# A change to a kernel

A Trainium2 kernel in raw Bass. Each change is traced through the code before it is run; then its result is given, and at the end why.

## The inputs

From the reference program:

~~~python
D_MODEL = 1024
BATCH = 1
SEQ = 256
DEPTH = 2
HEAD_DIM = 64
SWA_Q_HEADS = 8
SWA_KV_HEADS = 2
SWA_G = SWA_Q_HEADS // SWA_KV_HEADS
DSA_Q_HEADS = 8
DSA_KV_HEADS = 1
DSA_G = DSA_Q_HEADS // DSA_KV_HEADS
IDX_HEADS = 8
IDX_DIM = 32
TOPK_MAX = 256
WINDOW = 128
BLOCK = 128
ROPE_THETA = 10000.0
PLE_DIM = 256
MIX_WIDTH = (SWA_Q_HEADS + DSA_Q_HEADS) * HEAD_DIM
D_FF = -(-(8 * D_MODEL) // (3 * 256)) * 256
DN_ALPHA = (2 * DEPTH) ** 0.25
DN_BETA = (8 * DEPTH) ** -0.25
LN_EPS = 1e-5
NEG = -1e30
IN_SIZES = (SWA_Q_HEADS * HEAD_DIM, SWA_KV_HEADS * HEAD_DIM, SWA_KV_HEADS * HEAD_DIM,
            DSA_Q_HEADS * HEAD_DIM, DSA_KV_HEADS * HEAD_DIM, DSA_KV_HEADS * HEAD_DIM,
            IDX_HEADS * IDX_DIM, IDX_DIM, IDX_HEADS)
IN_COLS = sum(IN_SIZES)
MEM_LEN = 256
MLA_HEADS = 8
MLA_NOPE = 64
MLA_ROPE = 32
MLA_V = 64
MLA_Q_RANK = 384
MLA_KV_RANK = 256
ROPE_BASE = 10000.0
NSA_HEADS = 8
NSA_KV_HEADS = 2
NSA_GROUP = NSA_HEADS // NSA_KV_HEADS
NSA_DH = 64
def setup_inputs(seed=0):
    out = dict(first_inputs(seed))
    for name, value in second_inputs(seed + 1).items():
        if name != "x":
            out[name + "_2"] = value
    return out
def setup_inputs(seed=0):
    import zlib
    import numpy as np
    out = dict(_drawn_inputs(seed))
    spreads = {}
    factors = {'attn_sinks': 8.0,
     'idx_k_g': 7.342,
     'idx_k_b': 8.0,
     'ln_in_g_2': 2.711,
     'ln_mem_g_2': 8.0,
     'ln_mem_b_2': 5.586,
     'mla_cq_g_2': 8.0,
     'mla_ckv_g_2': 8.0,
     'nsa_pe_k_2': 8.0,
     'nsa_w1_k_2': 3.11,
     'nsa_b1_k_2': 8.0,
     'nsa_w2_k_2': 3.294,
     'nsa_pe_v_2': 8.0,
     'nsa_b1_v_2': 8.0,
     'ffn_conv_b_2': 6.466}
    for name, (base, spread) in spreads.items():
        noise = np.random.default_rng([zlib.crc32(name.encode()), seed]).standard_normal(out[name].shape)
        drawn = base * np.exp(spread * noise) if base else spread * noise
        out[name] = __import__('jax').numpy.asarray(drawn.astype(out[name].dtype))
    for name, factor in factors.items():
        out[name] = (out[name] * factor).astype(out[name].dtype)
    return out
~~~

## The kernel

This version passes the check below. Parts that the changes do not touch are left out, as marked.

~~~python
from contextlib import ExitStack
import math
import numpy as np
import concourse.bass as bass
from concourse import mybir
F32 = mybir.dt.float32
F32R = mybir.dt.float32r
I32 = mybir.dt.int32
ALU = mybir.AluOpType
ACT = mybir.ActivationFunctionType
AX = mybir.AxisListType
P = 128
S = 256
NT = S // P
D = 1024
KD = D // P
L = 2
TC = 256
FF = 2816
FS = FF // TC
H = 8
DH = 64
# ... lines 23 to 25 left out
MASKED = -1e31
NEG = -1e30
TAKEN = -3e38
TOPK = min(256, S // 4)
LOWEST = -3.4e38
QA, KA, VA, QB, KB, VB, QI, KI, WI, IN1 = 0, 512, 640, 768, 1280, 1344, 1408, 1664, 1696, 1704
IN1_GROUPS = ((KB, IN1), (QB, KB), (QA, 512), (512, QB))
CQ, CKV, KR, NQ, KC, KSL, VSL, KWN, VWN, GL, IN2 = 0, 384, 640, 672, 1184, 1440, 1568, 1696, 1824, 1952, 1976
IN2_GROUPS = ((0, 512), (512, 1024), (1024, 1536), (1536, IN2))
QR, KVR = 384, 256
XR = 2 * NT
# ... lines 37 to 43 stand in the diff
HI_STEPS = {1: (7, 8, 9), 2: (10, 11, 13)}
LO_STEPS = {1: (8, 9, 10), 2: (12, 13, 14)}
XQ_HALF = (20, 30)
# ... lines 47 to 49 left out
NL = 5
NW = 3
SWA, DSA, SLC, WIN, MLA = "swa", "dsa", "slc", "win", "mla"
def constants():
# ... lines 54 to 56 left out
    causal = np.where(diag, MASKED, 0.0)
# ... lines 58 to 108 left out
        tiles.append(((2, "kv", lm, k), rows(w["xa_wkv_2"][lm])[:, :, k * TC:(k + 1) * TC]))
# ... lines 110 to 117 left out
        by_groups(1, "pg", l, rows(w["w_pg"][l]), halves)
# ... lines 119 to 157 left out
    both = [(q, t) for q in range(head, n - tail) for t in range(NT)]
# ... lines 159 to 167 left out
    for _, _, _, t in units:
        for _ in range(2):
# ... lines 170 to 177 left out
def build(nc, w, c, out):
    tiles, ti, geo = plan_tiles(w)
# ... lines 180 to 211 left out
    def memory_slot(block, l, step):
        if step not in slots[block]:
            return None
        return FIRST_HALF[block, l] + slots[block].index(step)
# ... lines 216 to 220 left out
    with ExitStack() as ctx:
        def sb(name, shape, dt=F32):
            return ctx.enter_context(nc.sbuf_tensor(name, [P] + shape, dt))
        def sem(name):
            return ctx.enter_context(nc.semaphore(name))
        with nc.sbuf_tensor("raw", [P, NL, 2048], F32) as raw:
# ... lines 227 to 230 left out
        with nc.sbuf_tensor("sy", [P, 2, 2048], F32) as sy:
# ... lines 232 to 236 left out
        r1 = sb("r1", [4096])
        r2 = sb("r2", [4608])
        with nc.sbuf_tensor("r3r", [P, 4096], F32R) as r3r:
# ... lines 240 to 244 left out
        with nc.sbuf_tensor("cblocks", [P, 2560], F32) as cblocks:
# ... lines 246 to 248 left out
        causal = sb("causal", [S])
# ... lines 250 to 253 left out
        cos64 = sb("cos64", [NT, 64])
        sin64 = sb("sin64", [NT, 64])
# ... lines 256 to 266 left out
        wi_s = sb("wi_s", [NT, H])
        top8 = sb("top8", [8])
# ... lines 269 to 273 left out
        memT = sb("memT", [KD, S])
# ... lines 275 to 293 left out
        psw = ctx.enter_context(nc.psum_tensor("psw", [P, 4, 512], F32))
        psa = ctx.enter_context(nc.psum_tensor("psa", [P, 4, 512], F32))
# ... lines 296 to 301 left out
        tile_done = sem("tile_done")
# ... lines 303 to 329 left out
        proj_ready = sem("proj_ready")
        ki_var = sem("ki_var")
# ... lines 332 to 343 stand in the diff
        mix_hi = sem("mix_hi")
        mix_ready = sem("mix_ready")
# ... lines 346 to 387 left out
        kv_part = sem("kv_part")
        kv_staged = sem("kv_staged")
# ... lines 390 to 406 left out
        iscore = r3[:, 13 * S:13 * S + NT * S].rearrange("p (t k) -> p t k", t=NT)
        dmask = r2[:, NT * 13 * P:NT * 13 * P + NT * S].rearrange("p (t k) -> p t k", t=NT)
        memory = xraw[:].rearrange("p (t d) -> p t d", t=NT)
        gb2 = r3[:, 0:2 * D].rearrange("p (i d) -> p i d", i=2)
        soft = sy[:].rearrange("p b (h k) -> p b h k", h=H)
# ... lines 412 to 418 stand in the diff
        between_stage = pt[:, 3, :].rearrange("p (b c) -> p b c", b=2)
        stage = [r1[:, 3584:4096].rearrange("p (b c) -> p b c", b=2), gb[:, 1, 512:1024].rearrange("p (b c) -> p b c", b=2)]
# ... lines 421 to 454 left out
        def place(buf, i):
# ... lines 456 to 461 left out
        def tile_view(buf, i):
            return tile_flat(buf, i).rearrange("p (k c) -> p k c", k=tiles[i][1].shape[1])
        def loaded(i):
            if i in extra:
                return extra_loaded, 16 * (extra_use[i] + 1)
            return tile_loaded[seq[i] % NL], 16 * (seq[i] // NL + 1)
        def bank2(ps, b):
            return ps[:, b, :].rearrange("p (t c) -> p t c", t=2)
# ... lines 470 to 475 left out
        def bci(ap, n):
            return ap.unsqueeze(2).broadcast_to([P, ap.shape[1], n])
        norms = {}
        def add_norm(key, g, b, place=gb):
# ... lines 480 to 543 left out
        for l in range(L):
# ... lines 545 to 547 left out
            for i, kv in enumerate("kv"):
                add_param(0, b1_row(l, i), w[f"nsa_b1_{kv}_2"][l])
                add_param(0, pe_row(l, i), w[f"nsa_pe_{kv}_2"][l].rearrange("c d -> (c d)"))
# ... lines 551 to 557 stand in the diff
        def _(sp):
            for j, vec in enumerate((w["ln_in_g"], w["ln_in_b"])):
                sp.dma_start(gb_row[:, j, :], vec.rearrange("(o d) -> o d", o=1)).then_inc(gb_loaded, 16)
            sp.dma_start(xtok[:, 0, :], w["x"][0, 0:P, :]).then_inc(x_loaded[0], 16)
            sp.dma_start(ident[:], c["ident"]).then_inc(ident_loaded, 16)
            def load_gb(key):
# ... lines 564 to 566 left out
                elif x["n"]:
                    sp.wait_ge(x_ready, XR * max(z["n"] + 1 for z in norms.values() if z["place"] is gb and z["n"] < x["n"]))
                sp.dma_start(x["place"][:, 0, :], x["g"].partition_broadcast(P)).then_inc(gb_loaded, 16)
                sp.dma_start(x["place"][:, 1, :], x["b"].partition_broadcast(P)).then_inc(gb_loaded, 16)
# ... lines 571 to 605 left out
                sp.dma_start(tile_view("raw", i), tiles[i][1]).then_inc(loaded(i)[0], 16)
# ... lines 607 to 620 left out
        def _(pe):
# ... lines 622 to 637 left out
            def token_stage(block, name, l, n, ready, head, tail, free=lambda g, t: None, before={}):
                for q, t in passes(n, head, tail):
                    if (q, t) in before:
                        before[(q, t)]()
                    key = (block, name, l, q)
                    g, k0, whole = geo[key]
                    wh, wl = take(key)
                    kt, cols = wh.shape[1], wh.shape[2]
                    if k0 == 0:
                        free(g, t)
                    tok = slice(t * P, (t + 1) * P)
                    for kk in range(kt):
                        k = k0 + kk
                        turns_ready(ready, t, k)
                        ins = product(token_bank(g, t)[:, 0:cols], xhi[:, k, tok], xlo[:, k, tok], wh[:, kk, :],
                                      wl[:, kk, :], k == 0, k == KD - 1)
                    if t == 1:
                        ins.then_inc(tile_done, 1)
                    elif whole:
                        ins.then_inc(part_done, 1)
# ... lines 658 to 677 left out
            def by_features_wide(key, bank0, free, ready=None):
                wh, wl = take(key)
                for ch in range(TC // P):
                    bank = psw[:, bank0 + ch, :]
# ... lines 682 to 693 left out
            def by_features_by_token(keys, ready, read, turns):
# ... lines 695 to 706 left out
                for i, key in enumerate(keys):
# ... lines 708 to 716 left out
                    ins.then_inc(tile_done, 1)
            def norm_turns(key, t, src=xtok, staged=None):
                for b in range(2):
                    if staged is not None:
                        pe.wait_ge(kv_staged, staged + b + 1)
                    pe.wait_ge(x_ready, XR * norms[key]["n"] + 2 * t + b + 1)
                    for kk in range(4):
                        k = 4 * b + kk
                        ins = pe.transpose(turned_bank(t, b)[:, kk, :], src[:, t, k * P:(k + 1) * P], ident[:])
                    ins.then_inc(mem_turned if key[1] == "mem" else act_turned, 1)
# ... lines 727 to 733 left out
            def memory_half(n, out=psa[:, 3, 0:TC]):
                key, half = (2, "kv", n // 16, n // 2 % 8), n % 2
                pe.wait_ge(*loaded(ti[key]))
                weight, piece = tile_view("raw", ti[key]), slice(half * P, (half + 1) * P)
                for k in range(KD):
                    if key[3] < 4:
                        ins = pe.matmul(out, weight[:, k, piece], memT[:, k, :], start=k == 0, stop=k == KD - 1)
# ... lines 741 to 746 stand in the diff
            def attention(block, l, qT, kT, v, first_values=lambda t: None, filler=lambda step: None):
                first = 2 * unit0(block, l)
                count = 2 * sum(1 for x in units if x[0] == block and x[1] == l)
                for i in range(first, first + count + 3):
                    if i < first + count:
                        u, hf = divmod(i, 2)
                        kind, t = units[u][2:]
                        nk = (t + 1) * P
                        if i >= 2:
                            pe.wait_ge(smax_done, i - 1)
                        for b in range(2):
                            for a in range(2):
                                h = a * 4 + hf * 2 + b
                                ins = pe.matmul(psw[:, 2 * (i % 2) + a, b * S:b * S + nk],
                                                qT(kind, h, t), kT(kind, h, nk), start=True, stop=True)
# ... lines 762 to 772 stand in the diff
                        n = i - 3
                        u, hf = divmod(n, 2)
# ... lines 775 to 808 left out
            def ffn(block, l, f0, norm_key, behind_up=lambda: None, first_free=lambda bank: None, turns=None):
# ... lines 810 to 820 left out
                for s in range(FS):
# ... lines 822 to 840 left out
                    for j in down_steps(s):
# ... lines 842 to 844 left out
                        ins.then_inc(tile_done, 1)
                for t in range(NT):
                    for half in range(2):
                        ins = down(FS - 2, t, half)
                    if t == 1:
                        ins.then_inc(tile_done, 1)
                    for half in range(2):
                        ins = down(FS - 1, t, half)
                        ins.then_inc(tile_done if t == 1 and half == 1 else part_done, 1)
# ... lines 854 to 863 left out
            for l in range(L):
                x_in = (1, "in", 0) if l == 0 else (1, "2", l - 1)
                pe.wait_ge(p_ready, l + 1)
                pe.wait_ge(*loaded(ti[(1, "pp", l, 0)]))
                weight = tile_view("raw", ti[(1, "pp", l, 0)])
                for t in range(NT):
                    if t and l:
                        norm_turns(x_in, 0)
                    for half in range(2):
                        for kk in range(2):
                            tok = slice(t * P, (t + 1) * P)
                            col = slice(half * 512, (half + 1) * 512)
                            ins = pe.matmul(psw[:, 2 * t + half, :], pT[l][:, kk, tok], weight[:, kk, col],
# ... lines 877 to 885 stand in the diff
                    nk = (t + 1) * P
                    for h in range(H):
                        pr = slice(32 * (h % 4), 32 * (h % 4) + 32)
                        ins = pe.matmul(psa[:, h % 4, (h // 4) * S:(h // 4) * S + nk],
                                        headT[pr, 10 + h // 4, t * P:(t + 1) * P], headT[pr, 12, 0:nk],
                                        start=True, stop=True)
                    ins.then_inc(iscores_done, 1)
# ... lines 893 to 905 left out
                def first_heads():
                    if l == 0:
                        pe.wait_ge(mem_ready, KD)
                    pe.wait_ge(qki_roped, NT * (l + 1))
                    head_turns(0)
                    head_turns(1)
# ... lines 912 to 917 stand in the diff
                    else:
                        pe.wait_ge(proj_ready, 8 * l + 2 * (g - 2) + t + 1)
# ... lines 920 to 950 stand in the diff
                def gate_read(bank):
                    pe.wait_ge(pg_exp, 4 * l + (1, 3, 2, 4)[bank])
# ... lines 953 to 956 left out
            for l in range(L):
# ... lines 958 to 961 left out
                def second_turns():
# ... lines 963 to 965 left out
                    if l == 0:
                        pe.wait_ge(kv_staged, BORDER_HALF + 2)
# ... lines 968 to 986 left out
                for q in range(5):
# ... lines 988 to 993 left out
                    for kk in range(2):
                        for t in range(NT):
                            if q < 2:
                                src = nqp[:, t, (2 * q + kk) * P:(2 * q + kk + 1) * P]
                            elif q == 2:
                                c0 = (KSL, KWN)[kk]
                                src = proj2[:, t, c0:c0 + P]
                            else:
                                src = kdup[:, t, 2 * (q - 3) + kk, :, :].rearrange("p e d -> p (e d)")
# ... lines 1003 to 1028 left out
                    w1 = tile_view("raw", ti[key])
# ... lines 1030 to 1149 left out
        def _(act):
# ... lines 1151 to 1164 left out
            def turned_hi(key, t, hi=xhi):
                for b in range(2):
                    act.wait_ge(act_turned, 4 * turn[key] + 2 * t + b + 1)
                    nc.scalar.activation(hi[:, 4 * b:4 * b + 4, t * P:(t + 1) * P], turned_bank(t, b),
                                         ACT.Copy).then_inc(act_hi, 1)
            def mixed_hi(key):
                for b in range(4):
                    act.wait_ge(act_turned, 4 * turn[key] + b + 1)
                    nc.scalar.activation(xhi[:, 2 * b:2 * b + 2, :], bank2(psa, b), ACT.Copy).then_inc(act_hi, 1)
            def evict(block, name, l, n, head, copy, before={}, behind={}):
                for q, t in passes(n, head, 0):
                    key = (block, name, l, q)
                    g, _, whole = geo[key]
                    if (q, t) in before:
                        before[(q, t)]()
                    if whole:
                        if t == 0:
                            act.wait_ge(part_done, part[(block, name, l, g)])
                        else:
                            act.wait_ge(tile_done, ti[key] + 1)
# ... lines 1185 to 1201 left out
            def ffn_low(block, l, s, i):
                act.wait_ge(tile_done, ti[(block, "gu"[i], l, s)] + 1)
                nc.scalar.activation(low_part[:, i], psw[:, 2 * i:2 * i + 2, S:2 * S], ACT.Copy).then_inc(low_out, 1)
# ... lines 1205 to 1211 stand in the diff
                    act.wait_ge(kv_part, n // 2 + 1)
# ... lines 1213 to 1218 stand in the diff
                first = 2 * unit0(block, l)
                count = 2 * sum(1 for x in units if x[0] == block and x[1] == l)
                for i in range(first, first + count + 3):
                    if i - 3 >= first and i % 2 == 0:
                        kind, t = units[(i - 3) // 2][2:]
                        if kind != SLC:
                            j = mix_part(kind, t)
                            act.wait_ge(pv_done, i - 2)
# ... lines 1227 to 1232 stand in the diff
                        nk = (t + 1) * P
                        act.wait_ge(smax_done, i + 1)
# ... lines 1235 to 1238 left out
                        for b in range(2):
                            for a in range(2):
                                h = a * 4 + hf * 2 + b
                                ins = nc.scalar.activation(soft[:, u % 2, h, 0:nk], soft[:, u % 2, h, 0:nk], ACT.Exp,
                                                           bias=nmx[:, u % 2, h:h + 1], scale=1.0,
# ... lines 1244 to 1252 stand in the diff
                            act.wait_ge(pt_done, m + 1)
                            if m >= 4:
                                owner = max(x for x in range(len(chunk0) - 1) if chunk0[x] <= m - 4)
                                act.wait_ge(pv_done, owner + 1)
                            nc.scalar.activation(pt[:, m % 4, :], psa[:, m % 2, :], ACT.Copy).then_inc(pt_ready, 1)
                    if i - first in HI_STEPS[block]:
                        serve(memory_key(block, l, HI_STEPS[block].index(i - first)))
            for dst, src in angle_dmas:
                act.dma_start(dst, src).then_inc(angles_loaded, 16)
            for j in range(2):
                for half in range(2):
                    act.wait_ge(gb_spread, 2 * j + half + 1)
                    nc.scalar.activation(gb[:, j, half * 512:(half + 1) * 512], (psa if j == 0 else psw)[:, 2 + half, :],
                                         ACT.Copy).then_inc(gb_ready, 1)
# ... lines 1267 to 1271 left out
            for l in range(L):
                x_in = (1, "in", 0) if l == 0 else (1, "2", l - 1)
                for t in range(NT):
                    for half in range(2):
                        if t and half:
                            act.wait_ge(tile_done, ti[(1, "pp", l, 0)] + 1)
                        else:
                            act.wait_ge(pp_part, 3 * l + 2 * t + half + 1)
                        nc.scalar.activation(ple[:, t, half * 512:(half + 1) * 512], psw[:, 2 * t + half, :],
                                             ACT.Copy).then_inc(pp_ready, 1)
# ... lines 1282 to 1289 left out
                def heads_out(q):
                    act.wait_ge(heads_turned, 8 * l + q + 1)
# ... lines 1292 to 1305 stand in the diff
                        act.wait_ge(params_turned, 1)
                        for j, n in enumerate(param_rows):
                            ins = nc.scalar.activation(pcol[:, j, 0:n], psa[:, 2 + j // 4, (j % 4) * P:(j % 4) * P + n],
                                                       ACT.Copy)
                        ins.then_inc(params_ready, 1)
                def memory_out():
                    if l == 0:
                        act.wait_ge(params_ready, 1)
                        act.wait_ge(mem_turned, 2 * NT)
                        for k in range(KD):
                            nc.scalar.activation(memT[:, k, :].rearrange("p (t s) -> p t s", t=NT),
                                                 psa[:, k // 4:4:2, (k % 4) * P:(k % 4) * P + P], ACT.Identity,
                                                 bias=pcol[:, 0, mem_row + KD + k:mem_row + KD + k + 1],
                                                 scale=pcol[:, 0, mem_row + k:mem_row + k + 1]).then_inc(mem_ready, 1)
# ... lines 1320 to 1333 stand in the diff
                def gate_exp_out(g, t):
                    nc.scalar.activation(egate[:, 2 * g + t, :], token_bank(g, t), ACT.Exp,
                                         scale=-1.0).then_inc(pg_exp, 1)
                evict(1, "pg", l, 4, 3, gate_exp_out, {(1, 0): lambda: turned_hi((1, "1", l), 1)})
# ... lines 1338 to 1354 left out
            for l in range(L):
# ... lines 1356 to 1394 left out
                for t in range(NT):
                    kv = psw[:, 2 * t:2 * t + 2, :].rearrange("p b (h c) -> p (b h) c", h=4)
# ... lines 1397 to 1488 left out
        def _(dve):
# ... lines 1490 to 1541 left out
            def rope(x, cos, sin, t1, t2, writes):
                nh, wd = x.shape[1], x.shape[2]
                hw = wd // 2
                v.tensor_tensor(t1, x, bc(cos, nh), ALU.mult)
                v.tensor_tensor(t2[:, :, 0:hw], x[:, :, hw:wd], bc(sin[:, 0:hw], nh), ALU.mult)
                v.tensor_tensor(t2[:, :, hw:wd], x[:, :, 0:hw], bc(sin[:, hw:wd], nh), ALU.mult)
                dve.drain()
                for o, sel in writes:
                    ins = v.tensor_tensor(o, sel(t1), sel(t2), ALU.add)
                return ins
# ... lines 1552 to 1676 left out
            def angles():
# ... lines 1678 to 1694 left out
                for j in range(2):
                    src = angs[:, 0, :]
                    for cc in (c1, c2, c3):
                        v.scalar_tensor_tensor(out=angs[:, 4 + j, :], in0=angs[:, 1 + j, :], scalar=-cc, in1=src,
                                               op0=ALU.mult, op1=ALU.add)
                        src = angs[:, 4 + j, :]
# ... lines 1701 to 1727 left out
            for l in range(L):
                serve((1, "pp", l, 0))
                if l == 0:
# ... lines 1731 to 1739 left out
                    for t in range(NT):
                        v.tensor_scalar(vare[:, t:t + 1], meanvar[:, t, 1:2], LN_EPS, None, ALU.add).then_inc(ln_var, 1)
                    for t in range(NT):
                        scaled[0] += 1
                        dve.wait_ge(ln_rstd, scaled[0])
                        for half in range(2):
# ... lines 1746 to 1762 stand in the diff
                    if q < 6:
                        serve((1, "in", l, q))
                    if q == 1:
                        if l == 0:
                            dve.wait_ge(consts_loaded, 16 * n_const_dmas)
                        dve.wait_ge(proj_ready, 8 * l + 2)
# ... lines 1769 to 1774 left out
                        v.tensor_scalar(vare[:, 0:NT], meanvar[:, :, 1], LN_EPS, None, ALU.add).then_inc(ki_var, 1)
# ... lines 1776 to 1786 left out
                    if q == 2:
                        for t in range(NT):
                            x = proj1[:, t, QI:QI + 288].rearrange("p (h d) -> p h d", h=9)
                            a = t1[:, 0:288].rearrange("p (h d) -> p h d", h=9)
                            b = t2[:, 0:288].rearrange("p (h d) -> p h d", h=9)
                            rope(x, cos32[:, t, :], sin32[:, t, :], a, b, [
                                (roped[:, t, 10 * P:12 * P].rearrange("p (h d) -> p h d", h=8), lambda z: z[:, 0:8, :]),
                                (roped[:, t, 12 * P:13 * P].rearrange("p (h d) -> p h d", h=4),
# ... lines 1795 to 1801 stand in the diff
                            x = proj1[:, t, QB:QB + 576].rearrange("p (h d) -> p h d", h=9)
                            a = t1[:, 0:576].rearrange("p (h d) -> p h d", h=9)
                            b = t2[:, 0:576].rearrange("p (h d) -> p h d", h=9)
                            rope(x, cos64[:, t, :], sin64[:, t, :], a, b, [
                                (roped[:, t, 5 * P:9 * P].rearrange("p (r a d) -> p a r d", a=2, d=DH),
                                 lambda z: z[:, 0:8, :].rearrange("p (a r) d -> p a r d", a=2)),
                                (roped[:, t, 9 * P:10 * P].rearrange("p (h d) -> p h d", h=2),
                                 lambda z: z[:, 8:9, :].broadcast_to([P, 2, DH]))]).then_inc(qkb_roped, 1)
# ... lines 1810 to 1840 stand in the diff
                sc = DH ** -0.5
                attention(1, l, mask, {SWA: sc, DSA: sc}, top)
                residual_norm(1, "o", l, (1, "1", l), False, (1, "pg", l, 0))
# ... lines 1844 to 1855 left out
                for s in range(FS + 1):
                    f = FS * l + s
                    if s < FS:
# ... lines 1859 to 1866 left out
                        if s >= 3:
                            dve.wait_ge(tile_done, ti[(1, "d", l, s - 3)] + 1)
# ... lines 1869 to 1891 left out
            for l in range(L):
                for k in range(8):
                    serve((2, "in", l, k))
                    if k == 3:
                        dve.wait_ge(proj2_ready, 8 * l + 4)
                        for j, (c0, n) in enumerate(((CQ, QR), (CKV, KVR))):
                            for t in range(NT):
                                src = proj2[:, t, c0:c0 + n]
# ... lines 1900 to 2068 left out
        def _(pool):
# ... lines 2070 to 2077 left out
            def attention(block, l):
                first = 2 * unit0(block, l)
                count = 2 * sum(1 for x in units if x[0] == block and x[1] == l)
                for i in range(first, first + count):
                    u, hf = divmod(i, 2)
                    nk = (units[u][3] + 1) * P
# ... lines 2084 to 2092 left out
            for l in range(L):
                pool.wait_ge(ki_var, l + 1)
                g.tensor_tensor(rstd[:, 0:NT], vare[:, 0:NT], mhalf[:, 0:NT], ALU.pow).then_inc(ki_rstd, 1)
                t1 = pt[:, 1:3, :].rearrange("p a b -> p (a b)")[:, 0:640].rearrange("p (h d) -> p h d", h=10)
                t2 = pt[:, 2:4, :].rearrange("p a b -> p (a b)")[:, 384:1024].rearrange("p (h d) -> p h d", h=10)
                x = proj1[:, 0, QA:QA + 640].rearrange("p (h d) -> p h d", h=10)
                for h0, h1 in ((0, H), (H, H + 2)):
                    pool.wait_ge(proj_ready, 8 * l + (5 if h0 == 0 else 7))
                    n, hs = h1 - h0, slice(h0, h1)
                    g.tensor_tensor(t1[:, hs], x[:, hs], bc(cos64[:, 0, :], n), ALU.mult)
                    g.tensor_tensor(t2[:, hs, 0:32], x[:, hs, 32:64], bc(sin64[:, 0, 0:32], n), ALU.mult)
                    g.tensor_tensor(t2[:, hs, 32:64], x[:, hs, 0:32], bc(sin64[:, 0, 32:64], n), ALU.mult)
                    pool.drain()
# ... lines 2106 to 2115 stand in the diff
                    for _ in range(2 if l == L - 1 else 1):
                        norm_scale([t])
# ... lines 2118 to 2157 left out
~~~

## The check

Each version is built for the chip and then run in the instruction-level simulator with its race detector on. The run must end, and the outputs must be finite and agree with the reference within bounds. A version can fail by a data race, a semaphore race, a deadlock, NaN or inf, wrong values, a read of memory that it has not written, or a refusal by the build. The simulator fills memory that was never written with NaN and refuses most reads of bytes that still belong to an earlier tile.

## Change 1, to the kernel above

~~~diff
--- before.py
+++ after.py
@@ -37,7 +37,11 @@
 NC = 15
 MD = 96
 KVW = 160
-SLOTS1 = (1, 2, 3, 5, 7, 9)
+SLOTS1 = (1, 2, 4, 6, 8, 10)
+PIECES1 = (-1, 1, 1, 2, 3, 4, 5, 6, 7, 8, 9, 10)
+PIECE_BANKS = (3, 2, 3, 3, 3, 3)
+TOP_FIRST = (0, 3, 5)
+TOP_STEPS = {0: (0, 5, 6), 1: (0, 6, 8), 2: (1, 0, 2), 3: (1, 2, 4), 4: (1, 4, 6), 5: (1, 6, 8)}
 SLOTS2 = (0, 3, 5, 9, 11, 13)
 FIRST_HALF = {(1, 0): 0, (1, 1): 6, (2, 0): 14, (2, 1): 24}
 BORDER_HALF = 12
@@ -332,12 +336,13 @@
         ki_rstd = sem("ki_rstd")
         qki_roped = sem("qki_roped")
         qkb_roped = sem("qkb_roped")
+        qa_roped = [sem(f"qa_roped{t}") for t in range(NT)]
         qka_roped = [sem(f"qka_roped{t}") for t in range(NT)]
         heads_turned = sem("heads_turned")
         heads_ready = sem("heads_ready")
         iscores_done = sem("iscores_done")
         relu_done = sem("relu_done")
-        icomb_done = sem("icomb_done")
+        isum_ready = sem("isum_ready")
         scores_done = sem("scores_done")
         smax_done = sem("smax_done")
         exp_done = sem("exp_done")
@@ -412,7 +417,7 @@
         proj1 = r1[:, 0:NT * IN1].rearrange("p (t c) -> p t c", t=NT)
         roped = r2[:, 0:NT * 13 * P].rearrange("p (t c) -> p t c", t=NT)
         headT = r3[:, 0:13 * S].rearrange("p (b s) -> p b s", b=13)
-        relu = sy[:, 1, :].rearrange("p (h k) -> p h k", h=H)
+        relus = [sy[:, 1, :].rearrange("p (h k) -> p h k", h=H), cblocks[:, 0:2048].rearrange("p (h k) -> p h k", h=H)]
         ple = rt[:].rearrange("p (t d) -> p t d", t=NT)
         ptok = pt[:, 0, :].rearrange("p (t d) -> p t d", t=NT)
         pT = [cblocks[:, 2048:2560].rearrange("p (k s) -> p k s", k=2), r3[:, 0:512].rearrange("p (k s) -> p k s", k=2)]
@@ -551,7 +556,8 @@
             for j in range(3):
                 add_param(1 + 2 * l + j // 2, 44 * (j % 2), w["ffn_conv_w_2"][l, j])
             add_param(2 + 2 * l, 44, w["ffn_conv_b_2"][l])
-        head_groups = [(10, 11), (12,), (5, 6), (7, 8), (9,), (0, 1), (2, 3), (4,)]
+        head_groups = [(10, 11), (12,), (0, 1), (2, 3), (4,), (5, 6), (7, 8), (9,)]
+        head_banks = [(psa, 0), (psa, 1), (psw, 0), (psw, 2), (psw, 3), (psa, 0), (psa, 1), (psa, 2)]
         n_const_dmas, n_param_dmas = len(const_dmas), len(param_dmas)
         block = ctx.enter_context(nc.Block())
         @block.sync
@@ -741,6 +747,25 @@
                     else:
                         ins = pe.matmul(out, memT[:, k, piece], weight[:, k, :], start=k == 0, stop=k == KD - 1)
                 ins.then_inc(tile_done if half else kv_part, 1)
+            def memory_pieces(l, step):
+                for p in range(2 * len(SLOTS1)):
+                    if PIECES1[p] != step:
+                        continue
+                    n, part_ = FIRST_HALF[1, l] + p // 2, p % 2
+                    key, half = (2, "kv", n // 16, n // 2 % 8), n % 2
+                    out = psa[:, PIECE_BANKS[p // 2], 0:TC]
+                    if part_ == 0:
+                        pe.wait_ge(*loaded(ti[key]))
+                        if p >= 4:
+                            pe.wait_ge(kv_staged, n)
+                    weight, piece = tile_view("raw", ti[key]), slice(half * P, (half + 1) * P)
+                    for k in range(4 * part_, 4 * part_ + 4):
+                        if key[3] < 4:
+                            ins = pe.matmul(out, weight[:, k, piece], memT[:, k, :], start=k == 0, stop=k == KD - 1)
+                        else:
+                            ins = pe.matmul(out, memT[:, k, piece], weight[:, k, :], start=k == 0, stop=k == KD - 1)
+                    if part_:
+                        ins.then_inc(tile_done if half else kv_part, 1)
             def memory_between(n, banks):
                 for half in range(2):
                     memory_half(n + half, banks[:, 2 + half, 0:TC])
@@ -762,11 +787,13 @@
                         ins.then_inc(scores_done, 1)
                     if i > first:
                         filler(i - first)
-                    n = memory_slot(block, l, i - first)
-                    if n is not None:
-                        if n:
+                    if block == 1:
+                        memory_pieces(l, i - first)
+                    else:
+                        n = memory_slot(block, l, i - first)
+                        if n is not None:
                             pe.wait_ge(kv_staged, n)
-                        memory_half(n)
+                            memory_half(n)
                     if i == first:
                         filler(0)
                     if i - 3 >= first:
@@ -877,9 +904,10 @@
                                             start=kk == 0, stop=kk == 1)
                         ins.then_inc(tile_done if t and half else pp_part, 1)
                 def head_turns(q):
+                    bank, place = head_banks[q]
                     for j, b in enumerate(head_groups[q]):
                         for t in range(NT):
-                            ins = pe.transpose((psa if q < 2 else psw)[:, q % 4, j * S + t * P:j * S + (t + 1) * P],
+                            ins = pe.transpose(bank[:, place, j * S + t * P:j * S + (t + 1) * P],
                                                roped[:, t, b * P:(b + 1) * P], ident[:])
                     ins.then_inc(heads_turned, 1)
                 def index_scores(t):
@@ -912,6 +940,14 @@
                 def first_scores():
                     pe.wait_ge(heads_ready, 8 * l + 2)
                     index_scores(0)
+                def query_heads():
+                    for t in range(NT):
+                        pe.wait_ge(qa_roped[t], l + 1)
+                    pe.wait_ge(proj_ready, 8 * l + 6)
+                    head_turns(2)
+                    head_turns(3)
+                    pe.wait_ge(relu_done, NT * l + 1)
+                    index_scores(1)
                 def bank_free(g, t):
                     if g < 2:
                         pe.wait_ge(pp_ready, 4 * l + 2 * t + g + 1)
@@ -920,31 +956,35 @@
                 token_stage(1, "in", l, 7, x_in, 3, 0, bank_free,
                             {(2, 0): lambda: norm_turns(x_in, 1), (3, 0): param_turns,
                              (4, 0): memory_turns, (5, 0): first_heads,
-                             (6, 0): first_scores})
-                pe.wait_ge(relu_done, NT * l + 1)
-                index_scores(1)
+                             (6, 0): first_scores, (6, 1): query_heads})
+                pe.wait_ge(relu_done, NT * (l + 1))
+                memory_pieces(l, -1)
                 pe.wait_ge(proj_ready, 8 * (l + 1))
-                for q in range(2, 8):
-                    if q == 2:
-                        pe.wait_ge(qkb_roped, NT * (l + 1))
-                    if q == 5:
-                        for t in range(NT):
-                            pe.wait_ge(qka_roped[t], l + 1)
-                    if q >= 6:
-                        pe.wait_ge(heads_ready, 8 * l + q - 3)
+                for t in range(NT):
+                    pe.wait_ge(qka_roped[t], l + 1)
+                head_turns(4)
+                pe.wait_ge(qkb_roped, NT * (l + 1))
+                for q in range(5, 8):
                     head_turns(q)
-                pe.wait_ge(heads_ready, 8 * (l + 1))
-                pe.wait_ge(relu_done, NT * (l + 1))
+                pe.wait_ge(heads_ready, 8 * l + 5)
+                def heads_read(step):
+                    if step == 1:
+                        pe.wait_ge(heads_ready, 8 * (l + 1))
+                    if step == 3:
+                        pe.wait_ge(kv_staged, FIRST_HALF[1, l] + 2)
                 b0 = {SWA: 0, DSA: 5}
                 attention(
                     1, l,
                     lambda kind, h, t: headT[64 * (h // 4):64 * (h // 4) + 64, b0[kind] + h % 4, t * P:(t + 1) * P],
                     lambda kind, h, nk: headT[64 * (h // 4):64 * (h // 4) + 64, b0[kind] + 4, 0:nk],
                     lambda kind, h, kb: (proj1[:, kb, VA + DH * (h // 4):VA + DH * (h // 4) + DH] if kind == SWA
-                                         else proj1[:, kb, VB:VB + DH]))
-                pe.wait_ge(kv_staged, FIRST_HALF[1, l] + len(SLOTS1))
+                                         else proj1[:, kb, VB:VB + DH]),
+                    filler=heads_read)
+                def second_norm_turns():
+                    pe.wait_ge(kv_staged, FIRST_HALF[1, l] + len(SLOTS1))
+                    norm_turns((1, "1", l), 1)
                 token_stage(1, "o", l, 4, (1, "mix", l), 0, 3, before={(3, 1): lambda: norm_turns((1, "1", l), 0)})
-                token_stage(1, "pg", l, 4, (1, "1", l), 3, 0, before={(2, 0): lambda: norm_turns((1, "1", l), 1)})
+                token_stage(1, "pg", l, 4, (1, "1", l), 3, 0, before={(2, 0): second_norm_turns})
                 def next_p():
                     pe.wait_ge(ffn_summed, 2 * FS * (l + 1) - 1)
                     p_turns(l + 1, 0)
@@ -1205,7 +1245,7 @@
             def p_out(l, bank):
                 act.wait_ge(p_turned, l + 1)
                 nc.scalar.activation(pT[l], bank2(psw, bank), ACT.Copy).then_inc(p_ready, 1)
-            def memory_store(n, place, src=psa[:, 3, 0:TC]):
+            def memory_store(n, place, src=psa[:, 3, 0:TC], send=True):
                 if n % 2:
                     act.wait_ge(tile_done, ti[(2, "kv", n // 16, n // 2 % 8)] + 1)
                 else:
@@ -1213,6 +1253,9 @@
                 if n >= 2:
                     act.wait_ge(kv_stored[n % 2], 16 * (n // 2))
                 nc.scalar.activation(place, src, ACT.Copy).then_inc(kv_staged, 1)
+                if send:
+                    memory_send(n, place)
+            def memory_send(n, place):
                 act.wait_ge(kv_staged, n + 1)
                 act.dma_start(kv_halves[n], place).then_inc(kv_stored[n % 2], 16)
             def attention(block, l, filler=lambda step: None):
@@ -1227,6 +1270,10 @@
                             nc.scalar.activation(xhi[:, 2 * j - 2 * t:2 * j - 2 * t + 4, t * P:(t + 1) * P],
                                                  psa[:, 2, :].rearrange("p (k s) -> p k s", k=4),
                                                  ACT.Copy).then_inc(mix_hi, 1)
+                    half = memory_slot(block, l, i - first)
+                    if half is not None and block == 1:
+                        memory_store(half, stage[0][:, half % 2, :],
+                                     psa[:, PIECE_BANKS[half - FIRST_HALF[1, l]], 0:TC], False)
                     if i < first + count:
                         u, hf = divmod(i, 2)
                         kind, t = units[u][2:]
@@ -1244,9 +1291,11 @@
                                                            accum_out=den[:, u % 2, h:h + 1])
                         ins.then_inc(exp_done, 1)
                     filler(i - first)
-                    half = memory_slot(block, l, i - first)
                     if half is not None:
-                        memory_store(half, stage[block - 1][:, half % 2, :])
+                        if block == 1:
+                            memory_send(half, stage[0][:, half % 2, :])
+                        else:
+                            memory_store(half, stage[1][:, half % 2, :])
                     if first <= i - 2 < first + count:
                         n = i - 2
                         for m in range(chunk0[n], chunk0[n + 1]):
@@ -1292,14 +1341,12 @@
                     grp = head_groups[q]
                     nb = len(grp)
                     nc.scalar.activation(headT[:, grp[0]:grp[0] + nb, :],
-                                         bank2(psa if q < 2 else psw, q % 4)[:, 0:nb, :], ACT.Copy).then_inc(heads_ready, 1)
+                                         bank2(*head_banks[q])[:, 0:nb, :], ACT.Copy).then_inc(heads_ready, 1)
                 def rectified(t):
                     nk = (t + 1) * P
                     act.wait_ge(iscores_done, NT * l + t + 1)
-                    if t == 1:
-                        act.wait_ge(icomb_done, NT * l + 1)
                     for j in range(4):
-                        ins = nc.scalar.activation(relu[:, j:8:4, 0:nk], bank2(psa, j)[:, :, 0:nk], ACT.Relu)
+                        ins = nc.scalar.activation(relus[t][:, j:8:4, 0:nk], bank2(psa, j)[:, :, 0:nk], ACT.Relu)
                     ins.then_inc(relu_done, 1)
                 def params_out():
                     if l == 0:
@@ -1320,14 +1367,18 @@
                 def first_heads_out():
                     heads_out(0)
                     heads_out(1)
+                def query_heads_out():
+                    heads_out(2)
+                    heads_out(3)
+                    rectified(1)
                 def proj_out(g, t):
                     c0, c1 = IN1_GROUPS[g]
                     nc.scalar.activation(proj1[:, t, c0:c1], token_bank(g, t)[:, 0:c1 - c0],
                                          ACT.Copy).then_inc(proj_ready, 1)
                 evict(1, "in", l, 7, 3, proj_out, {(1, 0): second_tokens},
-                      {(2, 1): params_out, (3, 1): memory_out, (4, 1): first_heads_out, (5, 1): lambda: rectified(0)})
-                rectified(1)
-                for q in range(2, 8):
+                      {(2, 1): params_out, (3, 1): memory_out, (4, 1): first_heads_out, (5, 1): lambda: rectified(0),
+                       (6, 0): query_heads_out})
+                for q in range(4, 8):
                     heads_out(q)
                 attention(1, l)
                 around_norm(1, "o", l, (1, "1", l), False, (1, "pg", l, 0))
@@ -1746,17 +1797,26 @@
                             h = slice(half * 512, (half + 1) * 512)
                             v.tensor_scalar(memory[:, t, h], memory[:, t, h], meanvar[:, t, 0:1], rstd[:, t:t + 1],
                                             ALU.subtract, ALU.mult).then_inc(x_ready, 1)
-                def index_sum(t):
+                def first_index_sum():
+                    dve.wait_ge(relu_done, NT * l + 1)
+                    sc = iscore[:, 0, 0:P]
+                    for h in range(H):
+                        v.scalar_tensor_tensor(out=sc, in0=relus[0][:, h, 0:P], scalar=wi_s[:, 0, h:h + 1],
+                                               in1=causal[:, P:S] if h == 0 else sc, op0=ALU.mult, op1=ALU.add)
+                        dve.drain()
+                def top_rounds(t, r0, r1):
                     nk = (t + 1) * P
-                    dve.wait_ge(relu_done, NT * l + t + 1)
                     sc = iscore[:, t, 0:nk]
-                    cm = causal[:, S - nk:S]
-                    for h in range(H):
-                        ins = v.scalar_tensor_tensor(out=sc, in0=relu[:, h, 0:nk], scalar=wi_s[:, t, h:h + 1],
-                                                     in1=cm if h == 0 else sc, op0=ALU.mult, op1=ALU.add)
-                        if h < H - 1:
-                            dve.drain()
-                    ins.then_inc(icomb_done, 1)
+                    for _ in range(r0, r1):
+                        v.max(out=top8[:], in_=sc)
+                        dve.drain()
+                        v.match_replace(out=sc, in_to_replace=top8[:], in_values=sc, imm_value=TAKEN)
+                        dve.drain()
+                    if r1 == TOPK // 8:
+                        v.tensor_scalar(dmask[:, t, 0:nk], sc, TAKEN / 2, MASKED, ALU.is_gt, ALU.mult)
+                        dve.drain()
+                        v.tensor_tensor(dmask[:, t, 0:nk], dmask[:, t, 0:nk], causal[:, S - nk:S], ALU.add)
+                        dve.drain()
                 t1 = sy[:, 0, 0:640]
                 t2 = sy[:, 0, 640:1280]
                 for q in range(7):
@@ -1795,7 +1855,14 @@
                                  lambda z: z[:, 8:9, :].broadcast_to([P, 4, 32]))]).then_inc(qki_roped, 1)
                             dve.drain()
                     if q == 5:
-                        index_sum(0)
+                        dve.wait_ge(proj_ready, 8 * l + 6)
+                        rope(proj1[:, 1, QA:QA + 512].rearrange("p (h d) -> p h d", h=8), cos64[:, 1, :], sin64[:, 1, :],
+                             t1[:, 0:512].rearrange("p (h d) -> p h d", h=8),
+                             t2[:, 0:512].rearrange("p (h d) -> p h d", h=8), [
+                                 (roped[:, 1, 0:4 * P].rearrange("p (r a d) -> p a r d", a=2, d=DH),
+                                  lambda z: z.rearrange("p (a r) d -> p a r d", a=2))]).then_inc(qa_roped[1], 1)
+                        first_index_sum()
+                        top_rounds(0, TOP_FIRST[0], TOP_FIRST[1])
                     if q == 4:
                         dve.wait_ge(proj_ready, 8 * l + 4)
                         for t in range(NT):
@@ -1810,31 +1877,18 @@
                             dve.drain()
                 dve.wait_ge(proj_ready, 8 * (l + 1))
                 dve.drain()
-                rope(proj1[:, 1, QA:QA + 640].rearrange("p (h d) -> p h d", h=10), cos64[:, 1, :], sin64[:, 1, :],
-                     t1.rearrange("p (h d) -> p h d", h=10), t2.rearrange("p (h d) -> p h d", h=10), [
-                         (roped[:, 1, 0:4 * P].rearrange("p (r a d) -> p a r d", a=2, d=DH),
-                          lambda z: z[:, 0:8, :].rearrange("p (a r) d -> p a r d", a=2)),
-                         (roped[:, 1, 4 * P:5 * P].rearrange("p (h d) -> p h d", h=2),
-                          lambda z: z[:, 8:10, :])]).then_inc(qka_roped[1], 1)
+                rope(proj1[:, 1, KA:KA + 128].rearrange("p (h d) -> p h d", h=2), cos64[:, 1, :], sin64[:, 1, :],
+                     t1[:, 0:128].rearrange("p (h d) -> p h d", h=2), t2[:, 0:128].rearrange("p (h d) -> p h d", h=2), [
+                         (roped[:, 1, 4 * P:5 * P].rearrange("p (h d) -> p h d", h=2), lambda z: z)]).then_inc(qka_roped[1], 1)
                 serve((1, "in", l, 6))
-                index_sum(1)
                 dve.drain()
+                top_rounds(0, TOP_FIRST[1], TOP_FIRST[2])
                 def top(step):
-                    if step >= 6:
-                        return
-                    t, part_ = divmod(step, 3)
-                    nk = (t + 1) * P
-                    sc = iscore[:, t, 0:nk]
-                    for _ in range((part_ + 1) * (TOPK // 8) // 3 - part_ * (TOPK // 8) // 3):
-                        v.max(out=top8[:], in_=sc)
-                        dve.drain()
-                        v.match_replace(out=sc, in_to_replace=top8[:], in_values=sc, imm_value=TAKEN)
-                        dve.drain()
-                    if part_ == 2:
-                        v.tensor_scalar(dmask[:, t, 0:nk], sc, TAKEN / 2, MASKED, ALU.is_gt, ALU.mult)
-                        dve.drain()
-                        v.tensor_tensor(dmask[:, t, 0:nk], dmask[:, t, 0:nk], causal[:, S - nk:S], ALU.add)
-                        dve.drain()
+                    if step in TOP_STEPS:
+                        t, r0, r1 = TOP_STEPS[step]
+                        if t and r0 == 0:
+                            dve.wait_ge(isum_ready, l + 1)
+                        top_rounds(t, r0, r1)
                 def mask(kind, h, t):
                     nk = (t + 1) * P
                     return band[:, S - nk:S] if kind == SWA else dmask[:, t, 0:nk]
@@ -2106,10 +2160,20 @@
                     if h0 == 0:
                         g.tensor_tensor(roped[:, 0, 0:4 * P].rearrange("p (r a d) -> p a r d", a=2, d=DH),
                                         t1[:, 0:8, :].rearrange("p (a r) d -> p a r d", a=2),
-                                        t2[:, 0:8, :].rearrange("p (a r) d -> p a r d", a=2), ALU.add)
+                                        t2[:, 0:8, :].rearrange("p (a r) d -> p a r d", a=2),
+                                        ALU.add).then_inc(qa_roped[0], 1)
                     else:
                         g.tensor_tensor(roped[:, 0, 4 * P:5 * P].rearrange("p (h d) -> p h d", h=2),
                                         t1[:, 8:10, :], t2[:, 8:10, :], ALU.add).then_inc(qka_roped[0], 1)
+                pool.wait_ge(qki_roped, NT * (l + 1))
+                pool.wait_ge(relu_done, NT * (l + 1))
+                z = relus[1]
+                g.tensor_tensor(z, z, bci(wi_s[:, 1, :], S), ALU.mult)
+                for n in (4, 2, 1):
+                    pool.drain()
+                    g.tensor_tensor(z[:, 0:n], z[:, 0:n], z[:, n:2 * n], ALU.add)
+                pool.drain()
+                g.tensor_tensor(iscore[:, 1, :], z[:, 0, :], causal[:], ALU.add).then_inc(isum_ready, 1)
                 attention(1, l)
                 norm_scale()
                 for t in range(NT):
~~~

### Trace

1. Hunks in order.
- Constants: `SLOTS1` moves to (1,2,4,6,8,10); new `PIECES1`, `PIECE_BANKS`, `TOP_FIRST`, `TOP_STEPS`.
- Semaphores: `qa_roped[t]` and `isum_ready` added, `icomb_done` removed.
- `relus`: `sy[:, 1]` for t=0, `cblocks[:, 0:2048]` for t=1.
- `head_groups` reordered; `head_banks` psa0, psa1, psw0, psw2, psw3, psa0, psa1, psa2.
- PE `memory_pieces`: each kv half in two runs of four k, into psa 3 or 2; used in block 1 attention.
- PE `head_turns`, `query_heads` before (6,1), new tail, `heads_read`, `second_norm_turns`.
- ACT: `memory_store` split from `memory_send`; `heads_out`, `rectified`, `query_heads_out` behind (6,0).
- DVE: `first_index_sum`, `top_rounds`, t=1 rope split into q and k parts.
- Pool: increments `qa_roped[0]`, sums t=1 index scores into `iscore[:, 1]`.

2. psw banks. `bank_free` waits `pp_ready >= 4l+2t+g+1`, and pp fills `psw[:, 2*t+half]`, which puts group g in bank 2t+g%2 (`token_bank` itself is left out). `proj_ready` counts 2g+t+1. Do the turns overwrite unread projections? Turn 2 goes to psw0 (g2,t0, count 5), turn 3 to psw2 (g2,t1, count 6): `query_heads` waits `8*l+6`. Pass (6,0) sits in psw1 and (6,1) in psw3. Turn 4 into psw3 follows `proj_ready >= 8*(l+1)`. Score matmuls at steps 0 and 1 write psw0..3 after `heads_ready >= 8*l+5`, which covers copies 2, 3, 4. No bank is shared by two engines at once.

3. psa banks before attention. `index_scores(1)` writes psa0..3 after `relu_done >= NT*l+1`; copies 0 and 1 were already awaited in `first_scores`. `pe.wait_ge(relu_done, NT*(l+1))` precedes `memory_pieces(l, -1)` (psa3) and turns 5, 6, 7 (psa0, 1, 2). The group left open in psa3 (k 0..3) is safe: the Trainium skill, "PSUM — Partial Sum Buffer", states that a first matmul clears the written-bits only of the bank holding its output, and those turns start in other banks.

4. Pieces, l=0. `units` is left out; two kinds by two tiles give count 8 and steps 0..10, which fits `LO_STEPS` ending at 10.
- p0, step -1: n=0, psa3. p1, step 1: k 4..7, `kv_part` 1. ACT slot 1 waits `kv_part >= 1`, `kv_staged` 1.
- p2, step 1: n=1, psa2. `filler(1)` runs before `memory_pieces` and waits `heads_ready >= 8`, so copy 7 has left psa2.
- p3, step 2: `tile_done`. ACT slot 2 reads psa2, `kv_staged` 2. `heads_read(3)` waits `kv_staged >= 2` ahead of the `i - 3 >= first` block that first produces values in psa2.
- p4, step 3: n=2 waits `kv_staged >= 2`; p5 step 4; ACT slot 4.
- p6, step 5 waits 3; p8, step 7 waits 4; p10, step 9 waits 5 (ACT slot 8); p11, step 10, inside the loop; ACT slot 10.
For l=1, p0 (n=6) has no `kv_staged` wait, but `second_norm_turns` of l=0 waited for 6 on PE. All twelve pieces run and each psa3 reuse has its wait.

5. The removed `kv_staged` wait before stage "o". `memory_out` reads `psa[:, k//4:4:2]`, placing token tile t, part b in bank 2t+b. Turns for t=0 use psa0, 1; those for t=1 use psa2, 3 and now carry the wait. The psa3 read at slot 10 stays ordered.

6. Staging. `stage[0]` is r1[3584:4096], above `proj1` (3408). The copy for n waits `kv_stored[n%2] >= 16*(n//2)`, whose DMA was issued by `memory_send` at least two steps earlier on ACT. `memory_send` waits `kv_staged >= n+1` before its DMA. Nothing is read early.

7. Can the waits close a cycle? ACT `heads_out(2)` needs PE, which needs `qa_roped[0]` (Pool, `proj_ready` 5) and `qa_roped[1]` (DVE, `proj_ready` 6); ACT gave both counts earlier. DVE increments `qa_roped[1]` before it waits on `relu_done`. In attention, ACT step 2 needs PE step 2, which needs `smax_done >= 1` from DVE only. ACT step 4 needs `pv_done >= 2` and p5, both in PE step 4, fed by ACT step 3. PE step 9 needs ACT step 8, which needs PE step 8. Part-1 pieces have no waits. `serve` is left out. No cycle appears in the printed lines.

8. `heads_turned` and `heads_ready` rise in order q=0..7 on both engines; `b0` still maps blocks 0..4 to SWA and 5..9 to DSA. Steps 0 and 1 form one unit and have only blocks 0..4, 10..12 ready. Is that unit SWA? In the passing code `dmask[:, 0]` was finished only at top step 2, so the first unit cannot be DSA. Step 2 onward follows `heads_ready >= 8`.

9. Top rounds. `TOPK // 8` = 8. t=0: 0..3, 3..5, 5..6, 6..8, mask at step 1. t=1: 0..2, 2..4, 4..6, 6..8, mask at step 5, as before, with `isum_ready >= l+1` at step 2. Each `max`, `match_replace` and mask write has a `dve.drain()` behind it. Eight rounds per tile, none later than before.

10. DVE neighbours. The q=5 rope rewrites `t1`, `t2` after the drain that ends q=4. It has no trailing drain, but `first_index_sum` touches `sy[:, 1]` and `iscore`, and drains every trip before the k rope reuses `t1[:, 0:128]`. `causal[:, P:S]` equals the old `S - nk:S` for nk=128. The q rope covers columns 0:512 with 8 heads, the k rope 512:640 with 2; together they fill `roped[:, 1, 0:5P]`.

11. The removed `icomb_done`. It guarded the second write of `relu`; t=1 now has its own bytes. `soft` reuses `sy[:, 1]` only after DVE's drained sums. For l=1, `rectified(1)` follows Pool's l=0 reads through `isum_ready`, DVE's softmax and PE.

12. Pool sum. `z` is [128, 8, 256], wholly written by `rectified(1)` (heads j and j+4, nk=256) before `relu_done >= NT*(l+1)`. All operands are SBUF; `bci` gives [128, 8, 256]. Folds 4, 2, 1 leave the sum in `z[:, 0]`, each behind `pool.drain()`. The Trainium skill, "GPSIMD Engine Reference", warns about reads of partitions another core wrote; these operations stay within partitions. `causal` is ordered through `qki_roped`, since DVE waited `consts_loaded` at q=1. The write of `wi_s` is left out, and so is any other use of `cblocks[:, 0:2048]`; `pT[0]` holds 2048:2560 only. The changed summation order moves scores by rounding alone.

13. Earlier `headT` writes. Blocks 0..3 are r3[0:1024], overlapping `pT[1]` (r3[0:512]). Its matmuls precede the transposes that increment `heads_turned`, and the Trainium skill, "TensorE: Matmul & The Clock Gate", states that matmuls end in program order. The overwrite is behind them.

14. Weighing. No fault follows from the printed lines: banks, counts and rounds all agree, and no memory is added. The riskiest new access is half 1 borrowing psa2 between head copy 7 and the first value product, closed by `pe.wait_ge(heads_ready, 8 * (l + 1))` and `pe.wait_ge(kv_staged, FIRST_HALF[1, l] + 2)`. The remaining doubt lies in the unseen uses of `cblocks` and `wi_s`. The version is expected to pass.

Verdict before the run: it passes the check (chance of passing: 77 in 100).

### Result

The version passed the check. It also gave the right result on a Trainium2 chip.

## Why change 1 passed

A near version failed with a data race:

~~~text
PsumBankConflict: PSUM bank conflict (core 0): Activation READ(psa) and the earlier PE WRITE(psa) both use PSUM bank 7, partitions 0-31, and nothing orders them: the earlier instruction is PE instruction #315 and engine Activation is only synchronized with PE instructions through #303.
Prior Instruction I-997 :  PE Matmult out=[dt.float32@psa_set+1792:[[2048, 128], [1, 256]]] in=[dt.float32@memT_set+1792:[[2048, 128], [1, 256]], dt.float32@raw_set+8064:[[10240, 128], [1, 128]]] start_tensor_calc=False stop_tensor_calc=True tile_size=(128, 128) tile_position=(0, 0)  update:S[tile_done]++1
[cut]
~~~

From that version to this one (the hunks that bear on the fault; 2 others are left out):

~~~diff
--- before.py
+++ after.py
@@ -40,4 +40,5 @@
 SLOTS1 = (1, 2, 4, 6, 8, 10)
 PIECES1 = (-1, 1, 1, 2, 3, 4, 5, 6, 7, 8, 9, 10)
+PIECE_BANKS = (3, 2, 3, 3, 3, 3)
 TOP_FIRST = (0, 3, 5)
 TOP_STEPS = {0: (0, 5, 6), 1: (0, 6, 8), 2: (1, 0, 2), 3: (1, 2, 4), 4: (1, 4, 6), 5: (1, 6, 8)}
@@ -753,9 +754,9 @@
                     n, part_ = FIRST_HALF[1, l] + p // 2, p % 2
                     key, half = (2, "kv", n // 16, n // 2 % 8), n % 2
-                    out = psa[:, 3, half * TC:(half + 1) * TC]
+                    out = psa[:, PIECE_BANKS[p // 2], 0:TC]
                     if part_ == 0:
                         pe.wait_ge(*loaded(ti[key]))
-                        if n >= 2:
-                            pe.wait_ge(kv_staged, n - 1)
+                        if p >= 4:
+                            pe.wait_ge(kv_staged, n)
                     weight, piece = tile_view("raw", ti[key]), slice(half * P, (half + 1) * P)
                     for k in range(4 * part_, 4 * part_ + 4):
@@ -968,6 +969,8 @@
                 pe.wait_ge(heads_ready, 8 * l + 5)
                 def heads_read(step):
-                    if step == 2:
+                    if step == 1:
                         pe.wait_ge(heads_ready, 8 * (l + 1))
+                    if step == 3:
+                        pe.wait_ge(kv_staged, FIRST_HALF[1, l] + 2)
                 b0 = {SWA: 0, DSA: 5}
                 attention(
@@ -1251,4 +1254,7 @@
                     act.wait_ge(kv_stored[n % 2], 16 * (n // 2))
                 nc.scalar.activation(place, src, ACT.Copy).then_inc(kv_staged, 1)
+                if send:
+                    memory_send(n, place)
+            def memory_send(n, place):
                 act.wait_ge(kv_staged, n + 1)
                 act.dma_start(kv_halves[n], place).then_inc(kv_stored[n % 2], 16)
@@ -1265,4 +1271,8 @@
                                                  psa[:, 2, :].rearrange("p (k s) -> p k s", k=4),
                                                  ACT.Copy).then_inc(mix_hi, 1)
+                    half = memory_slot(block, l, i - first)
+                    if half is not None and block == 1:
+                        memory_store(half, stage[0][:, half % 2, :],
+                                     psa[:, PIECE_BANKS[half - FIRST_HALF[1, l]], 0:TC], False)
                     if i < first + count:
                         u, hf = divmod(i, 2)
~~~

The deciding rule is in the Trainium skill, "PSUM — Partial Sum Buffer", and the message agrees with it: two engines must not use one bank and quadrant at once, even on disjoint columns.

The near version put both kv halves in one bank, `psa[:, 3, half * TC:(half + 1) * TC]`. Its wait was `kv_staged, n - 1`, and half 1 had no such wait. I-997 writes `psa_set+1792`, which is 3·512+256, an odd half's columns. It reads `memT_set+1792` (k=7) and increments `tile_done`. The Activation read is likely `memory_store` of half 0, which waits only on `kv_part`. The gap from #303 to #315 fits p2, four score matmuls and p3: 12 instructions.

Here `PIECE_BANKS` sends half 1 to psa2, so its pieces, which have no `kv_staged` wait, miss the bank being read. Halves 2 to 5 reuse psa3 only behind `if p >= 4: pe.wait_ge(kv_staged, n)`. The earlier passing kernel guarded psa3 with the same wait on n.

The borrowed psa2 is fenced by `heads_read`: `heads_ready >= 8 * (l + 1)` at step 1 and `kv_staged >= FIRST_HALF[1, l] + 2` at step 3. Versions without those two waits: not run. The near version on a chip: not run; the skill page reports a collision error and wrong reads for such overlap.

The trace in hindsight. The forecast was right. Step 4 decided it: half 1 in psa2, waits 2, 3, 4, 5 before each psa3 reuse, and 6 across layers. Step 14 ranked the psa2 borrow riskiest, while the near version broke on psa3; step 4 closed that place without stating why half 1 needs its own bank.

Several steps rested on left-out lines: `token_bank` in step 2, `units` in steps 4 and 8, `serve` and the `pv_done` increments in step 7, `wi_s` and `cblocks[:, 0:2048]` in step 12. The race detector's pass and the chip's right result settle those doubts for these inputs.

To carry over. When TensorE output is moved into spare PSUM columns while ScalarE still copies an earlier result out, check the bank, not the columns. Each write needs either a different bank (or quadrant) or a wait that covers the latest read of that bank.
